# A change to a kernel

A Trainium2 kernel in raw Bass. Each change is traced through the code before it is run; then its result is given, and at the end why.

## The inputs

From the reference program:

~~~python
D_MODEL = 1024
BATCH = 1
SEQ = 512
DEPTH = 1
CHUNK = 64
POOL_WIDTH = D_MODEL // 2
POOL_GROUPS = 4
POOL_GROUP_DIM = POOL_WIDTH // POOL_GROUPS
POOL_WINDOWS = (2, 4, 8, 16)
CONV_WIDTH = D_MODEL // 2
CONV_K = 31
D_FF = 4 * D_MODEL
IN_COLS = POOL_WIDTH + 2 * CONV_WIDTH + 2 * D_MODEL
EPS = 1e-6
DEPTH_2 = 2
N_A_LAYERS = DEPTH_2 // 2
N_B_LAYERS = DEPTH_2 - N_A_LAYERS
A_HEADS = 8
A_DK = 128
A_DV = 128
A_CONV = 4
A_CHUNK = 64
A_QK = A_HEADS * A_DK
A_V = A_HEADS * A_DV
A_IN = 2 * A_QK + 2 * A_V + 2 * A_HEADS
B_HEADS = 16
B_KV_HEADS = 4
B_GROUP = B_HEADS // B_KV_HEADS
B_DH = 64
B_WINDOW = 128
B_BLOCK = 128
FFN_DIM = 2816
FFN_CONV = 3
_drawn_inputs = setup_inputs
def setup_inputs(seed=0):
    out = dict(first_inputs(seed))
    for name, value in second_inputs(seed + 1).items():
        if name != "x":
            out[name + "_2"] = value
    return out
def setup_inputs(seed=0):
    import zlib
    import numpy as np
    out = dict(_drawn_inputs(seed))
    spreads = {}
    factors = {'conv_ln_b': 5.376,
     'a_onorm_2': 3.128,
     'kv_norm_2': 4.917,
     'kv_b_2': 5.575,
     'b_norm_2': 8.0,
     'b_b_q_2': 8.0,
     'b_b_o_2': 14.699,
     'f_conv_b_2': 4.492,
     'b_sinks_2': 8.0}
    for name, (base, spread) in spreads.items():
        noise = np.random.default_rng([zlib.crc32(name.encode()), seed]).standard_normal(out[name].shape)
        drawn = base * np.exp(spread * noise) if base else spread * noise
        out[name] = __import__('jax').numpy.asarray(drawn.astype(out[name].dtype))
    for name, factor in factors.items():
        out[name] = (out[name] * factor).astype(out[name].dtype)
    return out
~~~

## The kernel

This version passes the check below. Parts that the changes do not touch are left out, as marked.

~~~python
from contextlib import ExitStack
import numpy as np
import concourse.bass as bass
from concourse import mybir
from concourse.alu_op_type import AluOpType as ALU
ACT = mybir.ActivationFunctionType
F32 = mybir.dt.float32
F32R = mybir.dt.float32r
P = 128
T = 512
NCH = T // P
D = 1024
# ... lines 13 to 17 left out
HEADS = 8
SLOTS = 4
LEAD = 2
# ... lines 21 to 28 left out
U_MLP = U_WO + 8
U_DELTA = U_MLP + 64
U_AOUT = U_DELTA + 32
# ... lines 32 to 60 left out
def build(nc, io):
    with ExitStack() as ctx:
# ... lines 63 to 67 left out
        for tag, squared, split in (("n0", 8, 8), ("ln", 4, 4), ("post0", 8, 0), ("n1", 8, 8), ("post1", 8, 0),
# ... lines 69 to 76 left out
            so_far["hi"] += split
# ... lines 78 to 88 left out
        def S(name):
            name = shared(name)[0]
            if name not in sems:
                sems[name] = ctx.enter_context(nc.semaphore(name))
            return sems[name]
        X = sb("X", KT * T)
        pairA = (sb("A_hi", KT * T, F32R), sb("A_lo", KT * T, F32R))
        pairB = (sb("B_hi", KT * T, F32R), sb("B_lo", KT * T, F32R))
        Y = sb("Y", KT * T)
        raw = sb("w_raw", SLOTS * 1024)
        w_hi = sb("w_hi", SLOTS * 1024, F32R)
        w_lo = sb("w_lo", SLOTS * 1024, F32R)
        par = sb("par", NPAR)
        half = sb("half", 8 + 96 + 22 * 3 + 22)
        cst = sb("cst", NCONST)
        ones = sb("ones", P)
        mhalf = sb("mhalf", 2 * NCH)
        R = sb("R", T)
        SQ = sb("SQ", 2 * T)
        SS = sb("SS", T)
        tok = sb("tok", 64)
        NSCR = 10260
        scr = sb("scr", NSCR)
        small = sb("small", 48 + KT * 16)
        rowp, tailw = small[:, 0:48], small[:, 48:48 + KT * 16]
        pw = (sb("pw_hi", 512, F32R), sb("pw_lo", 512, F32R))
        ps = [ctx.enter_context(nc.psum_tensor(f"ps{b}", [P, 512], F32)) for b in range(8)]
        def par_col(name, k=0):
            c = _cols[name][0] + k
            return par[:, c:c + 1] if isinstance(c, int) else par[:, bass.ds(c, 1)]
        def tile(buf, m, n=1):
            return buf[:, m * T:(m + n) * T] if isinstance(m, int) else buf[:, bass.ds(m * T, n * T)]
        ident = cst[:, C_ID:C_ID + P]
        tri = cst[:, C_TRI:C_TRI + P]
        TW = (pw[0][:, 0:KT * 16], pw[1][:, 0:KT * 16])
        o = 0
        def carve(n):
            nonlocal o
            o += n
            assert o <= NSCR, (o, NSCR)
            return scr[:, o - n:o]
        SG = carve(16 * T)
        UPW = T + 16
        VATH = carve(2 * T)
        VA, TH = VATH[:, 0:T], VATH[:, T:2 * T]
        TG = carve(2 * T)
        UP = [X[:, 4 * T + 2 * UPW:4 * T + 3 * UPW], VATH[:, 0:UPW], SQ[:, 0:UPW], Y[:, 4 * (T + CONV_K - 1) + T:4 * (T + CONV_K - 1) + T + UPW]]
        pwraw = SG[:, 0:512]
        PO = [SG[:, (8 + g) * T:(9 + g) * T] for g in range(4)]
        VPW = T + CONV_K - 1
        VP = Y[:, 0:4 * VPW]
        CTMP = Y[:, 4 * VPW + T:4 * VPW + 3 * T]
        CV = X[:, 0:4 * T]
        PAB = [X[:, 4 * T:4 * T + UPW], X[:, 4 * T + UPW:4 * T + 2 * UPW]]
        HS = [tile(Y, m) for m in range(4)] + [tile(X, m) for m in range(4, 8)]
        MS = SG[:, 0:2 * T]
        assert 4 * VPW + 3 * T <= KT * T
        block = ctx.enter_context(nc.Block())
        CREDIT = {"o_lo": 1, "t_lo": 1, "d_o1": 4, "d_o2": 1}
        for s in range(SLOTS):
            CREDIT[f"unit_done{s}"] = 1
            CREDIT[f"evac{s}"] = 1
        for name in ("mlp_sq", "gate_th"):
            CREDIT[name] = 4
        def count(name, n):
            return n + CREDIT.get(name, 0) + shared(name)[1]
        def credit(eng, *names):
            for name in names:
                eng.sem_inc(S(name), CREDIT[name])
        def rnd(base, i):
            assert base % SLOTS == 0
            return base // SLOTS + i
        def split_hi(act, r, s):
            act.wait_ge(S(f"raw_in{s}"), 16 * (r + 1))
            act.wait_ge(S(f"unit_done{s}"), count(f"unit_done{s}", r))
            c = slice(s * 1024, (s + 1) * 1024)
            nc.scalar.activation(w_hi[:, c], raw[:, c], ACT.Copy).then_inc(S(f"w_hi{s}"), 1)
        def split_lo(dve, r, s):
            dve.wait_ge(S(f"w_hi{s}"), count(f"w_hi{s}", r + 1))
# ... lines 168 to 180 stand in the diff
            pe.wait_ge(S(f"w_hi{s}"), count(f"w_hi{s}", r + 1))
            pe.wait_ge(S(f"w_lo{s}"), count(f"w_lo{s}", r + 1))
            pe.wait_ge(S(f"evac{(s + 2) % SLOTS}"), count(f"evac{(s + 2) % SLOTS}", r + 1 if s >= 2 else r))
        def blocks(pe, bank, s, pair, first, n, at=0, wait=None):
            for k in range(n):
                if wait:
                    wait(k)
                c = slice(s * 1024 + (at + k) * P, s * 1024 + (at + k + 1) * P)
                hi, lo = tile(pair[0], first + k), tile(pair[1], first + k)
                pe.matmul(ps[bank][:], w_hi[:, c], hi, start=k == 0, stop=False)
                pe.matmul(ps[bank][:], w_hi[:, c], lo, start=False, stop=False)
                last = pe.matmul(ps[bank][:], w_lo[:, c], hi, start=False, stop=k == n - 1)
            return last
        def part_blocks(pe, bank, s, pair, first, end, total=KT, wait=None):
            for k in range(first, end):
                if wait:
                    wait(k)
                c = slice(s * 1024 + k * P, s * 1024 + (k + 1) * P)
                hi, lo = tile(pair[0], k), tile(pair[1], k)
                pe.matmul(ps[bank][:], w_hi[:, c], hi, start=k == 0, stop=False)
                pe.matmul(ps[bank][:], w_hi[:, c], lo, start=False, stop=False)
                last = pe.matmul(ps[bank][:], w_lo[:, c], hi, start=False, stop=k == total - 1)
            return last
        def two_units(pe, r, pair, wait, late, n=KT):
            for s in range(2):
                unit_wait(pe, r, s)
                part_blocks(pe, s, s, pair, 0, n - late, n, wait)
            for s in range(2):
                part_blocks(pe, s, s, pair, n - late, n, n, wait).then_inc(S(f"unit_done{s}"), 1)
        def open_bank(s, spare):
            return s if s < 2 else spare + s - 2
        def open_segment(pe, r, s, pair, first, end, wait, spare):
            if first == 0:
                pe.wait_ge(S(f"w_hi{s}"), count(f"w_hi{s}", r + 1))
                pe.wait_ge(S(f"w_lo{s}"), count(f"w_lo{s}", r + 1))
                if s < 2:
                    pe.wait_ge(S(f"evac{s + 2}"), count(f"evac{s + 2}", r))
            last = part_blocks(pe, open_bank(s, spare), s, pair, first, end, KT, wait)
            if end == KT:
                last.then_inc(S(f"unit_done{s}"), 1)
        def open_hi(pe, r, s, pair, k, spare):
            if k == 0:
                pe.wait_ge(S(f"w_hi{s}"), count(f"w_hi{s}", r + 1))
                pe.wait_ge(S(f"w_lo{s}"), count(f"w_lo{s}", r + 1))
                if s < 2:
                    pe.wait_ge(S(f"evac{s + 2}"), count(f"evac{s + 2}", r))
            c = slice(s * 1024 + k * P, s * 1024 + (k + 1) * P)
            out = ps[open_bank(s, spare)][:]
            pe.matmul(out, w_hi[:, c], tile(pair[0], k), start=k == 0, stop=False)
            pe.matmul(out, w_lo[:, c], tile(pair[0], k), start=False, stop=False)
        def open_lo(pe, s, pair, k, spare):
            c = slice(s * 1024 + k * P, s * 1024 + (k + 1) * P)
            last = pe.matmul(ps[open_bank(s, spare)][:], w_hi[:, c], tile(pair[1], k), start=False, stop=k == KT - 1)
            if k == KT - 1:
                last.then_inc(S(f"unit_done{s}"), 1)
        def open_row(pe, tag):
            pe.wait_ge(S(tag + "_rt"), count(tag + "_rt", 1))
            spread(pe, tok[:, NCH:2 * NCH], 3).then_inc(S(tag + "_row"), 1)
        def open_loaded(pe, r, pair, tag, spare):
            wait = pair_wait(tag)(pe)
            for q in range(4):
                for s in range(q):
                    open_segment(pe, r, s, pair, 2 * q, 2 * q + 2, wait, spare)
                if q < 3:
                    open_segment(pe, r, q, pair, 0, 2 * q + 2, wait, spare)
            token_sums(pe, tag, KT, 2)
            open_segment(pe, r, 3, pair, 0, KT - 2, wait, spare)
            pe.wait_ge(S("cst_in"), count("cst_in", 16))
            open_row(pe, tag)
            open_segment(pe, r, 3, pair, KT - 2, KT, wait, spare)
        def open_by_tile(pe, r, pair, tag, spare):
            wait = pair_wait(tag)(pe)
            for k in range(KT):
# ... lines 254 to 261 left out
        def open_late(pe, r, pair, tag, spare, late=2):
            wait = pair_wait(tag)(pe)
            for s in range(3):
# ... lines 265 to 267 left out
                elif s == 2:
# ... lines 269 to 273 left out
        def unit_after_opening(pe, r, s, pair):
            pe.wait_ge(S(f"w_hi{s}"), count(f"w_hi{s}", r + 1))
            pe.wait_ge(S(f"w_lo{s}"), count(f"w_lo{s}", r + 1))
# ... lines 277 to 295 left out
        def norm_lo(dve, tag, g, pair, m):
            dve.wait_ge(S(tag + "_hi"), count(tag + "_hi", m + 1))
            nc.vector.scalar_tensor_tensor(out=tile(pair[1], m), in0=tile(X, m), scalar=par_col(g, m),
                                           in1=tile(pair[0], m).bitcast(F32), op0=ALU.mult, op1=ALU.subtract)\
# ... lines 300 to 376 left out
        HC = HEADS * NCH
# ... lines 378 to 380 left out
        NEA = carve(HEADS)
# ... lines 382 to 385 left out
        gc_rows = nc.dram_tensor("gc_rows", (HEADS, T), F32, kind="Internal").ap()
# ... lines 387 to 437 left out
        def delta_pe(pe, h, more):
            at = head_count(h)
            r = rnd(U_DELTA, h + 1)
            def out_part(s, first, end):
                if first == 0:
                    pe.wait_ge(S(f"w_hi{s}"), count(f"w_hi{s}", rnd(U_AOUT, 0) + 1))
                    pe.wait_ge(S(f"w_lo{s}"), count(f"w_lo{s}", rnd(U_AOUT, 0) + 1))
# ... lines 445 to 448 left out
            def part(s, first, n):
                if not more:
# ... lines 451 to 458 left out
            def fill(l, second):
                n = 2 * l + 4 + second
                part(n // KT, n % KT, 1)
# ... lines 462 to 471 left out
            part(0, 0, 2)
            pe.wait_ge(S("zeros"), count("zeros", ZEROS))
            for i in range(2):
# ... lines 475 to 478 left out
                part(0, 2 + 2 * i, 2)
# ... lines 480 to 562 left out
            for c in range(NCH):
# ... lines 564 to 575 left out
                if more:
                    part(2, 2 + c, 1)
                elif c:
# ... lines 579 to 583 left out
            if more:
                part(2, 6, 2)
                token_major_kq(pe, head_count(h + 1))
                part(3, 0, 3)
# ... lines 588 to 594 left out
            if more:
                part(3, 3, 5)
# ... lines 597 to 600 left out
        def conv_c0(act, h, k):
            act.wait_ge(S(f"evac{k}"), count(f"evac{k}", rnd(U_DELTA, h) + 1))
            nc.scalar.activation(AC[k % 2], AU[k % 2][:, APAD:APAD + T], ACT.Copy,
                                 scale=half[:, bass.ds(8 + (k * 8 + h) * 4 + 3, 1)]).then_inc(S("d_c0"), 1)
        def conv_tanh(act, h, k):
# ... lines 606 to 608 left out
            else:
                act.wait_ge(S(f"evac{k}"), count(f"evac{k}", rnd(U_DELTA, h) + 1))
# ... lines 611 to 634 left out
        def delta_act(act, h, more):
            at = head_count(h)
            a = nc.scalar
            r = rnd(U_DELTA, h + 1)
# ... lines 639 to 651 left out
            if more:
# ... lines 653 to 656 left out
            for l in range(1, 6):
                for i in range(2):
# ... lines 659 to 662 left out
                    else:
                        for b in range(2):
                            half_ = slice(64 * b, 64 * b + 64)
                            a.activation(two(TTF[:, 2 * i * P:2 * (i + 1) * P])[half_, :, half_],
                                         two(ps[6 + i][:, 0:P])[half_], ACT.Copy).then_inc(S("d_ttc"), 1)
                if more:
                    if l == 1:
                        conv_c0(act, h + 1, 0)
                    elif l == 2:
                        act.wait_ge(S("d_la"), at("d_la", 5))
                        decay_start(act, h + 1)
                    elif l == 3:
                        ahead(act, split_hi, r, 2)
                    elif l == 4:
                        decay_end(act, h + 1)
                    else:
                        conv_c0(act, h + 1, 1)
                        conv_tanh(act, h + 1, 0)
            for i in range(2):
                act.wait_ge(S("d_pw"), at("d_pw", i + 1))
                a.activation(WT[:, 2 * i * P:2 * (i + 1) * P], ps[4 + i][:, 0:2 * P], ACT.Copy, scale=-1.0)\
                    .then_inc(S("d_wt"), 1)
            if more:
                ahead(act, split_hi, r, 3)
                conv_tanh(act, h + 1, 1)
            else:
                for k in range(2):
                    ahead(act, split_hi, rnd(U_AOUT, 0), k)
            token_squares(act, at, "d_osq", "d_po", 1, 6, SUMO, SQO)
            if more:
                conv_c0(act, h + 1, 2)
            act.wait_ge(S("d_orow"), at("d_orow", 1))
            token_scale(act, "d_o1", KG, 6, lambda c: TK[:, 28 + c:29 + c])
            if more:
                kq_squares(act, head_count(h + 1))
                conv_tanh(act, h + 1, 2)
            act.wait_ge(S("d_o2"), at("d_o2", 1))
            a.activation(tile(pairB[0], h), O2, ACT.Copy).then_inc(S("o_hi"), 1)
            if more:
                conv_act(act, h + 1, 3)
        def conv_dve(dve, h, k, step, bank=None):
            at = head_count(h)
            v = nc.vector
            if step == 0:
                evacuate(dve, rnd(U_DELTA, h), k, AU[k % 2][:, APAD:APAD + T], 1.0, R[:], bank=bank)
            elif step < 4:
                tap = 3 - step
                if step == 1:
                    dve.wait_ge(S("d_c0"), at("d_c0", k + 1))
                else:
                    dve.wait_ge(S("d_tap"), at("d_tap", 3 * k + step - 1))
                v.scalar_tensor_tensor(out=AC[k % 2], in0=AU[k % 2][:, tap:tap + T],
                                       scalar=half[:, bass.ds(8 + (k * 8 + h) * 4 + tap, 1)],
                                       in1=AC[k % 2], op0=ALU.mult, op1=ALU.add).then_inc(S("d_tap"), 1)
            else:
                dve.wait_ge(S("d_th"), at("d_th", k + 1))
                out = [KQv[:, :, 1, :], KQv[:, :, 0, :], v3(VT)][k]
                v.scalar_tensor_tensor(out=out, in0=v3(AT[k % 2]), scalar=1.0, in1=v3(AC[k % 2]),
                                       op0=ALU.add, op1=ALU.mult).then_inc(S("d_qkv"), 1)
        def decay_mask(dve, h):
            dve.wait_ge(S("d_eg"), head_count(h)("d_eg", 1))
            nc.vector.tensor_tensor(v3(DT), v3(DT), over_chunks(cst[:, C_NEG:C_NEG + P]), ALU.add)\
                .then_inc(S("d_mask"), 1)
        def kq_scales(dve, h):
            at = head_count(h)
            v = nc.vector
            dve.wait_ge(S("d_sq"), at("d_sq", NCH))
            v.tensor_scalar(TK[:, 4:8], SUMK, EPS, None, ALU.add).then_inc(S("d_s1"), 1)
            dve.wait_ge(S("d_s1"), at("d_s1", 1))
            v.reciprocal(TK[:, 0:4], TK[:, 4:8]).then_inc(S("d_s1"), 1)
            dve.wait_ge(S("d_s1"), at("d_s1", 2))
            v.tensor_tensor(TK[:, 16:20], TK[:, 0:4], head_col(BETA, h, 0, 4), ALU.mult).then_inc(S("d_s1"), 1)
            dve.wait_ge(S("d_s1"), at("d_s1", 3))
            v.tensor_tensor(TK[:, 20:24], TK[:, 16:20], head_col(EKD, h, 0, 4), ALU.mult).then_inc(S("d_s1"), 1)
        def delta_dve(dve, h, more):
            at = head_count(h)
            v = nc.vector
            r = rnd(U_DELTA, h + 1)
            def conv(k, *steps):
# ... lines 742 to 750 stand in the diff
                g = ps[4 - c // 2][:, (c % 2) * 256:(c % 2 + 1) * 256].rearrange("p (n t) -> p n t", n=2)
                v.scalar_tensor_tensor(out=LAv[:, c, :, :], in0=g, scalar=TK[:, 16 + c:17 + c],
                                       in1=chunk(DT, c).unsqueeze(1).broadcast_to([P, 2, P]),
                                       op0=ALU.mult, op1=ALU.mult).then_inc(S("d_la"), 1)
                if c % 2:
                    i = c // 2
                    x = two(pair64(XB, i))
                    dve.wait_ge(S("d_la"), at("d_la", c + 1))
                    for b in range(2):
                        half_ = slice(64 * b, 64 * b + 64)
                        v.tensor_tensor(x[half_], LAv[half_, 2 * i:2 * i + 2, 0, half_],
                                        twice(level(0))[half_], ALU.mult).then_inc(S("d_x"), 1)
                    dve.wait_ge(S("d_x"), at("d_x", 2 * i + 2))
                    v.tensor_tensor(two(pair64(TTC, i)), twice(ident64), x, ALU.subtract).then_inc(S("d_tt"), 1)
            dve.wait_ge(S("d_th"), at("d_th", 4))
            v.scalar_tensor_tensor(out=GT, in0=AT[1], scalar=1.0, in1=AC[1], op0=ALU.add, op1=ALU.mult)\
                .then_inc(S("d_gate"), 1)
            v.tensor_tensor(v3(QD), KQv[:, :, 1, :], v3(EG), ALU.mult).then_inc(S("d_la"), 1)
            for l in range(1, 7):
                for i in range(2):
                    dve.wait_ge(S("d_px"), at("d_px", 2 * l - 1 + i))
                    if l < 6:
                        v.tensor_tensor(two(pair64(XB, i)), two(ps[4 + i][:, 0:P]), twice(level(l)), ALU.mult)\
# ... lines 774 to 782 stand in the diff
                elif l == 4:
# ... lines 784 to 790 stand in the diff
                    if l < 6:
                        t = columns(pair64(TC, i), l, 0)
                        v.tensor_tensor(t, t, columns(ps[6 + i][:, 0:P], l, 0), ALU.subtract).then_inc(S("d_tt"), 1)
# ... lines 794 to 815 stand in the diff
                if c < NCH - 1:
                    dve.wait_ge(S("d_ps"), at("d_ps", c + 1))
                    add = ps[2][:, (c % 2 + 1) * P:(c % 2 + 2) * P]
                    if c == 0:
                        v.tensor_copy(ST[1], add).then_inc(S("d_s"), 1)
                    else:
                        dve.wait_ge(S("d_s"), at("d_s", c))
                        v.scalar_tensor_tensor(out=ST[(c + 1) % 2], in0=ST[c % 2], scalar=head_col(EGL, h, c),
                                               in1=add, op0=ALU.mult, op1=ALU.add).then_inc(S("d_s"), 1)
                if c == 0:
                    conv(1, 1)
                elif c == 1:
                    dve.wait_ge(S("d_la"), at("d_la", 5))
                    conv(0, 4)
                elif c == 2:
                    conv(1, 2)
                else:
# ... lines 833 to 841 stand in the diff
            v.scalar_tensor_tensor(out=TK[:, 12:16], in0=SUMO, scalar=1.0 / P, in1=TK[:, 8:12],
                                   op0=ALU.mult, op1=ALU.add).then_inc(S("d_oms"), 1)
            conv(2, 1, 2, 3)
            if more:
                kq_scales(dve, h + 1)
            dve.wait_ge(S("d_ro"), at("d_ro", 1))
            dve.wait_ge(S("o_lo"), at("o_lo", 0))
            v.scalar_tensor_tensor(out=O2, in0=ps[7][:], scalar=par_col("onorm"), in1=GT,
                                   op0=ALU.mult, op1=ALU.mult).then_inc(S("d_o2"), 1)
# ... lines 851 to 860 stand in the diff
            nc.gpsimd.tensor_tensor(tile(pairB[1], h), O2, tile(pairB[0], h).bitcast(F32), ALU.subtract)\
                .then_inc(S("o_lo"), 1)
        def evacuate(dve, r, k, out, scalar, in1, op1=ALU.mult, op0=ALU.mult, bank=None):
            evac_wait(dve, r, k)
            return nc.vector.scalar_tensor_tensor(out=out, in0=ps[k % 2 if bank is None else bank][:], scalar=scalar, in1=in1,
                                                  op0=op0, op1=op1).then_inc(S(f"evac{k}"), 1)
        def residual_pe(pe, base, pair, wait, n=KT, late=2, begun=False, closing=False):
            if begun:
                for s in range(2):
                    part_blocks(pe, s, s, pair, n - late, n, n, wait).then_inc(S(f"unit_done{s}"), 1)
            else:
                two_units(pe, rnd(base, 0), pair, wait, late, n)
            for i in range(2):
                for s in range(0 if i else 2, SLOTS - (closing and i)):
                    unit(pe, rnd(base, i), s, pair, n)
        def residual_act(act, base, tag, g, pair, end=False, opened=False):
            for i in range(2):
                for k in range(SLOTS):
                    m, r = 4 * i + k, rnd(base, i)
                    if opened and m < LEAD:
                        ahead(act, split_hi, r, k + LEAD)
                    elif not (end and m >= KT - LEAD or opened and m < SLOTS):
                        ahead(act, split_hi, r, k)
                    act.wait_ge(S(f"evac{k}"), count(f"evac{k}", r + 1))
                    if g:
                        nc.scalar.activation(tile(pair[0], m), tile(X, m), ACT.Copy, scale=par_col(g, m))\
                            .then_inc(S(tag + "_hi"), 1)
                    square(act, tag, m, tile(X, m))
        def residual_dve(dve, base, tag, g, pair, bias=None, end=False, opened=False):
            for i in range(2):
                for k in range(SLOTS):
                    m, r = 4 * i + k, rnd(base, i)
                    if not (end and m >= KT - LEAD or opened and m < SLOTS):
                        ahead(dve, split_lo, r, k)
                    evacuate(dve, r, k, tile(X, m), par_col(bias, m) if bias else 0.0, tile(X, m), ALU.add, ALU.add,
                             bank=open_bank(k, 4) if opened and i == 0 else k % 2)
                    if opened and m < LEAD:
                        ahead(dve, split_lo, r, k + LEAD)
                    if g and m:
                        norm_lo(dve, tag, g, pair, m - 1)
            if g:
                norm_lo(dve, tag, g, pair, KT - 1)
        FU = [AU[0][:, 0:T + FPAD], AU[1][:, 0:T + FPAD]]
        FC = AC
        FT = AT[0]
        PR = [KQ[:, 0:T], KQ[:, T:2 * T]]
        def ffn_bases(base):
            first = 0
            for n in MID_GROUPS:
                yield base, base + 2 * n, first, n
                base, first = base + 2 * n + 8, first + n
        def hidden_rounds(eng, base, first, n, one_round, opened=1):
            start = 0
            if first == 0:
                one_round(0, True)
                start = opened
            with eng.Fori(start, n // 2) as i:
                one_round(i, False)
        def ffn_pe(pe, L, base, inpair, mid, ntag, end=False):
            t = f"f{L}"
            for up, down, first, n in ffn_bases(base):
                def one_round(i, begin):
                    if begin:
                        open_late(pe, rnd(up, i), inpair, ntag, 4)
                        for s in range(SLOTS):
                            (unit_after_opening if s < 2 else unit)(pe, rnd(up, 1), s, inpair)
                        return
                    for s in range(SLOTS):
                        unit(pe, rnd(up, i), s, inpair)
                hidden_rounds(pe, up, first, n, one_round, opened=2)
                def wait_mid(k):
                    pe.wait_ge(S(t + "_hi"), count(t + "_hi", first + k + 1))
                    pe.wait_ge(S(t + "_lo"), count(t + "_lo", first + k + 1))
# ... lines 934 to 940 left out
        def ffn_act(act, L, base, mid, ntag, next_tag, next_g, next_pair, end=False):
            t = f"f{L}"
            for up, down, first, n in ffn_bases(base):
# ... lines 944 to 971 left out
                if first + n < 22:
                    with act.Fori(0, 2) as i:
# ... lines 974 to 977 left out
        def ffn_dve(dve, L, base, mid, ntag, next_tag, next_g, next_pair, end=False):
# ... lines 979 to 991 left out
            for up, down, first, n in ffn_bases(base):
# ... lines 993 to 1023 left out
                if first + n < 22:
                    with dve.Fori(0, 2) as i:
# ... lines 1026 to 1031 left out
        def ffn_pool(pool, L, base, mid):
            t = f"f{L}"
            for up, down, first, n in ffn_bases(base):
                with pool.Fori(0, n // 2) as i:
                    for j in range(2):
                        pool.wait_ge(S(t + "_hi"), count(t + "_hi", first + 2 * i + j + 1))
                        nc.gpsimd.tensor_tensor(tile(mid[1], 2 * i + j), PR[j],
                                                    tile(mid[0], 2 * i + j).bitcast(F32), ALU.subtract)\
# ... lines 1040 to 1095 left out
        def attention_pe(pe):
# ... lines 1097 to 1106 left out
            def part(m, first, end):
# ... lines 1108 to 1123 left out
            part(1, 0, 2)
            pe.wait_ge(S("v_t"), count("v_t", 2))
            scores_pe(pe, 0, 0)
            part(1, 2, 5)
            scores_pe(pe, 0, 1)
            part(1, 5, KT)
            part(2, 0, 2)
            for t in range(KT):
# ... lines 1132 to 1134 left out
                part(t + 2, cuts[0], cuts[1])
# ... lines 1136 to 1138 left out
                part(t + 2, cuts[1], cuts[2])
                transpose_pe(pe, t, 1)
                part(t + 2, cuts[2], cuts[3])
# ... lines 1142 to 1190 left out
        def attention_dve(dve):
# ... lines 1192 to 1251 left out
            def output_lo(t):
                dve.wait_ge(S("t_hi"), count("t_hi", t + 1))
                v.tensor_tensor(tile(pairA[1], t), ps[6 + t % 2][:], tile(pairA[0], t).bitcast(F32), ALU.subtract)\
# ... lines 1255 to 1265 left out
            for t in range(KT):
                more = t < KT - 1
                if more:
# ... lines 1269 to 1273 left out
                if more:
# ... lines 1275 to 1283 left out
        def second_block_pe(pe):
            wait_na = pair_wait("na")(pe)
            for k in range(KT):
                pe.wait_ge(S("na_hi"), count("na_hi", k + 1))
                for s in range(2):
                    open_hi(pe, rnd(U_DELTA, 0), s, pairA, k, 4)
# ... lines 1290 to 1292 left out
                c = slice(k * 16, (k + 1) * 16)
# ... lines 1294 to 1301 left out
            open_segment(pe, rnd(U_DELTA, 0), 2, pairA, 0, 3, wait_na, 4)
# ... lines 1303 to 1306 left out
            open_segment(pe, rnd(U_DELTA, 0), 2, pairA, 3, 6, wait_na, 4)
            open_row(pe, "na")
            open_segment(pe, rnd(U_DELTA, 0), 2, pairA, 6, KT, wait_na, 4)
            open_segment(pe, rnd(U_DELTA, 0), 3, pairA, 0, KT, wait_na, 4)
# ... lines 1311 to 1316 left out
            for s in range(2, SLOTS):
                pe.wait_ge(S(f"evac{s}"), count(f"evac{s}", rnd(U_DELTA, 0) + 1))
# ... lines 1319 to 1321 left out
            for h in range(HEADS - 1):
                delta_pe(pe, h, True)
            delta_pe(pe, HEADS - 1, False)
# ... lines 1325 to 1332 left out
        def second_block_act(act):
# ... lines 1334 to 1336 left out
            for k in range(2):
                ahead(act, split_hi, rnd(U_DELTA, 0), k)
            norm_act(act, "na", "a_norm", pairA, lambda e, m: e.wait_ge(S("x2"), count("x2", m + 1)))
            for k in range(2, SLOTS):
                ahead(act, split_hi, rnd(U_DELTA, 0), k)
# ... lines 1342 to 1368 left out
            with act.Fori(0, HEADS - 1) as h:
                delta_act(act, h, True)
            delta_act(act, HEADS - 1, False)
# ... lines 1372 to 1374 left out
            ffn_act(act, 1, U_FFN1, pairA, "n_f1", "fin", None, None, end=True)
        def second_block_dve(dve):
            v = nc.vector
            for u in AU:
                v.memset(u[:, 0:APAD], 0.0).then_inc(S("zeros"), 1)
            v.memset(TTF, 0.0).then_inc(S("zeros"), 1)
            levels = cst[64:P, C_LVL:C_LVL + 6 * P].rearrange("p (l b t) -> p l b t", l=6, b=2)
            v.tensor_copy(levels[:, :, 0, :], levels[:, :, 1, :]).then_inc(S("zeros"), 1)
            for b in range(2):
                half_ = slice(64 * b, 64 * b + 64)
                v.tensor_copy(ident64[half_], ident[half_, half_]).then_inc(S("zeros"), 1)
            dve.wait_ge(S("tail"), count("tail", 1))
            v.tensor_copy(DT[0:16, :], ps[6][0:16, :]).then_inc(S("tail_copy"), 1)
            token_mean(dve, "na", 2, D)
            for k in range(1, SLOTS):
                ahead(dve, split_lo, rnd(U_DELTA, 0), k)
            def hc(ap):
                return ap.rearrange("p (h c) -> p h c", c=NCH)
            dve.wait_ge(S("na_rt"), count("na_rt", 1))
            dve.wait_ge(S("tail_tok"), count("tail_tok", 1))
            for c in range(NCH):
                v.tensor_scalar(BA[:, c * 16:(c + 1) * 16], ps[6][:, c * 16:(c + 1) * 16],
                                tok[:, NCH + c:NCH + c + 1], None, ALU.mult).then_inc(S("g_v"), 1)
            dve.wait_ge(S("g_v"), count("g_v", 4))
            v.tensor_copy(hc(BETA), BAv[:, 0:8, :]).then_inc(S("g_v"), 1)
            v.tensor_tensor(hc(G), BAv[:, 8:16, :], rowp[:, 8:16].unsqueeze(2).broadcast_to([P, HEADS, NCH]),
                            ALU.add).then_inc(S("g_v"), 1)
            dve.wait_ge(S("g_v"), count("g_v", 6))
            v.scalar_tensor_tensor(out=Z1, in0=G, scalar=-1.0, in1=G, op0=ALU.mult, op1=ALU.max)\
                .then_inc(S("g_z"), 1)
            def conv0(k, *steps):
                for step in steps:
                    conv_dve(dve, 0, k, step, bank=open_bank(k, 4))
            dve.wait_ge(S("zeros"), count("zeros", ZEROS))
            dve.wait_ge(S("na_R"), count("na_R", 1))
            conv0(0, 0)
            conv0(1, 0)
            dve.wait_ge(S("g_act"), count("g_act", 4))
            v.scalar_tensor_tensor(out=Z1, in0=G, scalar=0.0, in1=Z2, op0=ALU.max, op1=ALU.add)\
                .then_inc(S("g_v"), 1)
            v.tensor_scalar(BETA, BETA, 0.5, 0.5, ALU.mult, ALU.add).then_inc(S("g_v"), 1)
            dve.wait_ge(S("g_v"), count("g_v", 8))
            v.tensor_tensor(hc(Z2), hc(Z1), NEA.unsqueeze(2).broadcast_to([P, HEADS, NCH]), ALU.mult)\
                .then_inc(S("g_v"), 1)
            dve.wait_ge(S("g_v"), count("g_v", 9))
            v.tensor_scalar(G, Z2, -1.0, None, ALU.mult).then_inc(S("g_tok"), 1)
            conv0(0, 1, 2, 3)
            conv0(0, 4)
            conv0(1, 1, 2, 3)
            conv0(1, 4)
            conv0(2, 0)
            dve.wait_ge(S("d_qkv"), count("d_qkv", 2))
            evacuate(dve, rnd(U_DELTA, 0), 3, AC[1], 0.5, R[:], bank=open_bank(3, 4))
            dve.wait_ge(S("g_sum"), count("g_sum", 2))
            dve.wait_ge(S("g_done"), count("g_done", 3))
            v.tensor_tensor(EKD, ps[6][:, 128:128 + HC], NGC, ALU.add).then_inc(S("ekd_sub"), 1)
            conv0(2, 1, 2, 3, 4)
            dve.wait_ge(S("g_done"), count("g_done", 4))
            decay_mask(dve, 0)
            kq_scales(dve, 0)
            with dve.Fori(0, HEADS - 1) as h:
                delta_dve(dve, h, True)
            delta_dve(dve, HEADS - 1, False)
            residual_dve(dve, U_AOUT, "nf0", "f_norm0", pairA, opened=True)
            ffn_dve(dve, 0, U_FFN0, pairB, "nf0", "kv", "kv_norm", pairA)
            attention_dve(dve)
            ffn_dve(dve, 1, U_FFN1, pairA, "n_f1", "fin", None, None, end=True)
            token_mean(dve, "fin", 4, D)
            dve.wait_ge(S("fin_row"), count("fin_row", 1))
            dve.wait_ge(S("fin_sq"), count("fin_sq", 8))
            for m in range(KT):
                v.scalar_tensor_tensor(out=tile(X, m), in0=tile(X, m), scalar=par_col("final", m), in1=ps[5][:],
                                           op0=ALU.mult, op1=ALU.mult).then_inc(S("final"), 1)
# ... lines 1448 to 1455 stand in the diff
            sum_squares(pool, "kv", KT)
            token_rsqrt(pool, "kv")
            sum_squares(pool, "n_f1", KT)
            token_rsqrt(pool, "n_f1")
            ffn_pool(pool, 1, U_FFN1, pairA)
            sum_squares(pool, "fin", KT)
            token_rsqrt(pool, "fin")
        @block.sync
        def _(sp):
            sp.dma_start(par[:], io["par"]).then_inc(S("par_in"), 16)
            for q in range(SLOTS):
                sp.dma_start(tile(X, 2 * q, 2), io["xT"][:, 2 * q * T:2 * (q + 1) * T]).then_inc(S(f"x_in{q}"), 16)
                sp.dma_start(raw[:, q * 1024:(q + 1) * 1024], io["ws"][q]).then_inc(S(f"raw_in{q}"), 16)
            sp.dma_start(cst[:], io["cst"]).then_inc(S("cst_in"), 16)
            sp.dma_start(rowp, io["row"].broadcast_to([P, 48])).then_inc(S("row_in"), 16)
            sp.dma_start(tailw, io["tail"]).then_inc(S("row_in"), 16)
            sp.dma_start(pwraw, io["pw"]).then_inc(S("pw_in"), 16)
            with sp.Fori(1, U_END // SLOTS) as r:
                for s in range(SLOTS):
                    sp.wait_ge(S(f"w_lo{s}"), count(f"w_lo{s}", r))
                    sp.dma_start(raw[:, s * 1024:(s + 1) * 1024],
                                 io["ws"][bass.ds(r * SLOTS + s, 1)].rearrange("a p n -> p (a n)"))\
                        .then_inc(S(f"raw_in{s}"), 16)
            for m in range(0, KT, 2):
                sp.wait_ge(S("final"), count("final", m + 2))
                sp.dma_start(io["out"][:, m * T:(m + 2) * T], tile(X, m, 2)).then_inc(S("out"), 16)
            sp.wait_ge(S("out"), 16 * (KT // 2))
        @block.tensor
        def _(pe):
            credit(pe, *(f"unit_done{s}" for s in range(SLOTS)))
            pe.wait_ge(S("const"), count("const", 2))
            def glu_round(i, first):
                if first:
                    open_loaded(pe, rnd(U_GLU, i), pairA, "n0", 6)
                    return
                for s in range(SLOTS):
                    (unit_after_opening if s < 2 else unit)(pe, rnd(U_GLU, i), s, pairA)
            glu_round(0, True)
            glu_round(1, False)
            for s in range(SLOTS):
                unit(pe, rnd(U_POOL, 0), s, pairA)
            def gate_round(i):
                for s in range(SLOTS):
                    unit(pe, rnd(U_GATE, i), s, pairA)
            def mix(g):
                pe.wait_ge(S("pooled_lo"), count("pooled_lo", g + 1))
                if g > 1:
                    pe.wait_ge(S("mixed_lo"), count("mixed_lo", g - 1))
                c = slice(g * P, (g + 1) * P)
                hi, lo = tile(pairB[0], g), tile(pairB[1], g)
                b = 2 + g % 2
                pe.matmul(ps[b][:], pw[0][:, c], hi, start=True, stop=False)
                pe.matmul(ps[b][:], pw[0][:, c], lo, start=False, stop=False)
                pe.matmul(ps[b][:], pw[1][:, c], hi, start=False, stop=True).then_inc(S("mix_done"), 1)
            gate_round(0)
            gate_round(1)
            pe.wait_ge(S("pw_hi"), count("pw_hi", 1))
            pe.wait_ge(S("pw_lo"), count("pw_lo", 1))
            mix(0)
            mix(1)
            gate_round(2)
            mix(2)
            mix(3)
            gate_round(3)
            def branch(s, half_, first, wait=None):
                return blocks(pe, s % 2 + 2 * half_, s, pairB, first, 4, 4 * half_, wait=wait)
            for j in range(4):
                pe.wait_ge(S("conv_out"), count("conv_out", j + 1))
                last = pe.matmul(ps[4][:], ones[:], tile(CV, j), start=j == 0, stop=j == 3)
            last.then_inc(S("ln_mean"), 1)
            pe.wait_ge(S("mixed_lo"), count("mixed_lo", 4))
            for s in range(SLOTS):
# ... lines 1528 to 1537 left out
            for k in range(4):
                pair_wait("ln")(pe)(k)
                for s in range(2):
                    for half_ in range(2):
                        c = slice(s * 1024 + (4 * half_ + k) * P, s * 1024 + (4 * half_ + k + 1) * P)
                        hi, lo = tile(pairB[0], k), tile(pairB[1], k)
                        out = ps[s + 2 * half_][:]
                        pe.matmul(out, w_hi[:, c], hi, start=k == 0, stop=False)
                        pe.matmul(out, w_hi[:, c], lo, start=False, stop=False)
                        last = pe.matmul(out, w_lo[:, c], hi, start=False, stop=k == 3)
# ... lines 1548 to 1573 left out
            with pe.Fori(1, 3) as g:
# ... lines 1575 to 1580 left out
        def _(act):
# ... lines 1582 to 1622 left out
            for i in range(4):
                for k in range(SLOTS):
# ... lines 1625 to 1630 left out
                    elif i > 1 and k == 0:
# ... lines 1632 to 1704 left out
            with act.Fori(1, 3) as g:
# ... lines 1706 to 1709 left out
        def _(dve):
# ... lines 1711 to 1767 left out
            def split_ahead(u):
                if u + LEAD not in POOL_SPLIT_UNITS:
                    split_lo(dve, (u + LEAD) // SLOTS, (u + LEAD) % SLOTS)
            glu_round(0, True)
            dve.wait_ge(S("pw_hi"), count("pw_hi", 1))
            v.tensor_tensor(pw[1][:], pwraw, pw[0][:].bitcast(F32), ALU.subtract).then_inc(S("pw_lo"), 1)
# ... lines 1774 to 1781 left out
            def mixed_lo(g):
                dve.wait_ge(S("mixed_hi"), count("mixed_hi", g + 1))
                v.scalar_tensor_tensor(out=tile(pairB[1], 4 + g), in0=ps[2 + g % 2][:], scalar=par_col("pool_scale", g),
                                       in1=tile(pairB[0], 4 + g).bitcast(F32), op0=ALU.mult, op1=ALU.subtract)\
# ... lines 1786 to 1819 left out
            def ln_lo(j):
                dve.wait_ge(S("ln_hi"), count("ln_hi", j + 1))
                v.tensor_tensor(tile(pairB[1], j), tile(CV, j), tile(pairB[0], j).bitcast(F32), ALU.subtract)\
# ... lines 1823 to 1898 left out
            with dve.Fori(1, 3) as g:
# ... lines 1900 to 1902 left out
            v.tensor_tensor(TW[1], tailw, TW[0].bitcast(F32), ALU.subtract).then_inc(S("pw_lo"), 1)
# ... lines 1904 to 1910 left out
            ahead(dve, split_lo, rnd(U_DELTA, 0), 0)
            second_block_dve(dve)
        @block.gpsimd
        def _(pool):
# ... lines 1915 to 1922 left out
            for g, window in enumerate(POOL_WINDOWS):
# ... lines 1924 to 1946 left out
                g_.tensor_tensor(PO[g], dst[:, 16:UPW], u[:, 16:UPW], ALU.subtract).then_inc(S("pooled"), 1)
                pool.wait_ge(S("pooled"), count("pooled", g + 1))
            for g in range(4):
                pool.wait_ge(S("pooled_hi"), count("pooled_hi", g + 1))
                g_.tensor_tensor(tile(pairB[1], g), PO[g], tile(pairB[0], g).bitcast(F32), ALU.subtract)\
                    .then_inc(S("pooled_lo"), 1)
            for u in POOL_SPLIT_UNITS:
                r, s = u // SLOTS, u % SLOTS
                pool.wait_ge(S(f"w_hi{s}"), count(f"w_hi{s}", r + 1))
                c = slice(s * 1024, (s + 1) * 1024)
                g_.tensor_tensor(w_lo[:, c], raw[:, c], w_hi[:, c].bitcast(F32), ALU.subtract)\
                    .then_inc(S(f"w_lo{s}"), 1)
            sum_squares(pool, "ln", 4)
            token_rsqrt(pool, "ln")
            def lo_part(tag, m, src, dst, ready=None):
                pool.wait_ge(S(tag + "_hi"), count(tag + "_hi", ready if ready is not None else m + 1))
                g_.tensor_tensor(tile(dst[1], m), src, tile(dst[0], m).bitcast(F32), ALU.subtract)\
# ... lines 1964 to 1970 left out
            with pool.Fori(0, 4) as g:
# ... lines 1972 to 1979 left out
def _pack(inp):
# ... lines 1981 to 2006 left out
    for h in range(HEADS):
        for part in range(4):
            put(_blocks(a_in, 0, 8, 8 * part + h))
# ... lines 2010 to 2088 left out
~~~

## The check

Each version is built for the chip and then run in the instruction-level simulator with its race detector on. The run must end, and the outputs must be finite and agree with the reference within bounds. A version can fail by a data race, a semaphore race, a deadlock, NaN or inf, wrong values, a read of memory that it has not written, or a refusal by the build. The simulator fills memory that was never written with NaN and refuses most reads of bytes that still belong to an earlier tile.

## Change 1, to the kernel above

~~~diff
--- before.py
+++ after.py
@@ -168,13 +168,11 @@
             c = slice(s * 1024, (s + 1) * 1024)
             nc.vector.tensor_tensor(w_lo[:, c], raw[:, c], w_hi[:, c].bitcast(F32), ALU.subtract)\
                 .then_inc(S(f"w_lo{s}"), 1)
-        def split_lo_half(dve, r, s, part):
-            if part == 0:
-                dve.wait_ge(S(f"w_hi{s}"), count(f"w_hi{s}", r + 1))
-            c = slice(s * 1024 + part * 512, s * 1024 + (part + 1) * 512)
-            last = nc.vector.tensor_tensor(w_lo[:, c], raw[:, c], w_hi[:, c].bitcast(F32), ALU.subtract)
-            if part:
-                last.then_inc(S(f"w_lo{s}"), 1)
+        def split_lo_pool(pool, r, s):
+            pool.wait_ge(S(f"w_hi{s}"), count(f"w_hi{s}", r + 1))
+            c = slice(s * 1024, (s + 1) * 1024)
+            nc.gpsimd.tensor_tensor(w_lo[:, c], raw[:, c], w_hi[:, c].bitcast(F32), ALU.subtract)\
+                .then_inc(S(f"w_lo{s}"), 1)
         def ahead(eng, split, r, k):
             split(eng, r + (k + LEAD) // SLOTS, (k + LEAD) % SLOTS)
         def unit_wait(pe, r, s):
@@ -742,9 +740,6 @@
                 if more:
                     for step in steps:
                         conv_dve(dve, h + 1, k, step)
-            def split(k, part):
-                if more:
-                    split_lo_half(dve, r + (k + LEAD) // SLOTS, (k + LEAD) % SLOTS, part)
             dve.wait_ge(S("d_gram"), at("d_gram", 1))
             for c in range(NCH):
                 dve.wait_ge(S("d_dt"), at("d_dt", c + 1))
@@ -774,9 +769,7 @@
                             .then_inc(S("d_x"), 1)
                     else:
                         v.tensor_copy(pair64(XB, 2 + i)[64:P], ps[4 + i][64:P, 0:P]).then_inc(S("d_x"), 1)
-                if l == 1:
-                    split(0, 0)
-                elif l == 2:
+                if l == 2:
                     conv(0, 0)
                 elif l == 3:
                     conv(0, 1)
@@ -784,7 +777,7 @@
                     conv(0, 2)
                 elif l == 5:
                     conv(0, 3)
-                else:
+                elif l == 6:
                     conv(1, 0)
                 for i in range(2):
                     dve.wait_ge(S("d_pt"), at("d_pt", 2 * l - 1 + i))
@@ -794,22 +787,13 @@
                     else:
                         v.tensor_scalar(two(TTF[:, 2 * i * P:2 * (i + 1) * P])[0:64, :, 64:P],
                                         two(ps[6 + i][:, 0:P])[0:64], -1.0, None, ALU.mult).then_inc(S("d_tt"), 1)
-                if l == 1:
-                    split(0, 1)
-                elif l == 2:
-                    split(1, 0)
-                elif l == 3:
-                    split(1, 1)
+                if l == 3:
                     dve.wait_ge(S("d_sq"), at("d_sq", 2 * NCH))
                     v.tensor_scalar(TK[:, 8:12], SUMQ, EPS, EPS * P, ALU.add, ALU.mult)\
                         .then_inc(S("d_sq_eps"), 1)
                 elif l == 4:
                     if more:
                         decay_mask(dve, h + 1)
-                elif l == 5:
-                    split(2, 0)
-                else:
-                    split(2, 1)
             for c in range(NCH):
                 dve.wait_ge(S("d_pv"), at("d_pv", c + 1))
                 v.tensor_copy(VN[c % 2], ps[3 + 4 * (c % 2)][:, 0:P]).then_inc(S("d_vn"), 1)
@@ -833,9 +817,7 @@
                     conv(1, 3)
                 if c < 2 and not more:
                     ahead(dve, split_lo, rnd(U_AOUT, 0), c)
-            split(3, 0)
             conv(1, 4)
-            split(3, 1)
             conv(2, 0)
             dve.wait_ge(S("d_osq"), at("d_osq", NCH))
             dve.wait_ge(S("d_sq_eps"), at("d_sq_eps", 1))
@@ -851,10 +833,14 @@
             conv(2, 4)
             if more:
                 evacuate(dve, r, 3, AC[1], 0.5, R[:])
-        def delta_pool(pool, h):
+        def delta_pool(pool, h, more):
             at = head_count(h)
+            r = rnd(U_DELTA, h + 1)
             pool.wait_ge(S("d_s1"), at("d_s1", 1))
             nc.gpsimd.tensor_tensor(TK[:, 24:28], TK[:, 4:8], mhalf[:, 4:8], ALU.pow).then_inc(S("d_sqk"), 1)
+            if more:
+                for k in range(SLOTS):
+                    ahead(pool, split_lo_pool, r, k)
             pool.wait_ge(S("d_oms"), at("d_oms", 1))
             nc.gpsimd.tensor_tensor(TK[:, 28:32], TK[:, 12:16], mhalf[:, 0:4], ALU.pow).then_inc(S("d_orow"), 1)
             pool.wait_ge(S("o_hi"), at("o_hi", 1))
@@ -1448,8 +1434,9 @@
         def second_block_pool(pool):
             sum_squares(pool, "na", KT)
             token_rsqrt(pool, "na")
-            with pool.Fori(0, HEADS) as h:
-                delta_pool(pool, h)
+            with pool.Fori(0, HEADS - 1) as h:
+                delta_pool(pool, h, True)
+            delta_pool(pool, HEADS - 1, False)
             sum_squares(pool, "nf0", KT)
             token_rsqrt(pool, "nf0")
             ffn_pool(pool, 0, U_FFN0, pairB)
~~~

### Trace

1. Hunks, in order.
 - `split_lo_half` (DVE, half a slot at a time) is replaced by `split_lo_pool`, a whole slot on GpSimd. It touches `raw`, `w_hi`, `w_lo`, and the semaphores `w_hi{s}` and `w_lo{s}`.
 - `delta_dve` loses its local `split`, its calls at l = 1, 2, 3, 5, 6 and its two calls after the chunk loop. The middle branch becomes `elif l == 6: conv(1, 0)`.
 - `delta_pool` gains `more`, `r`, and four `ahead(pool, split_lo_pool, r, k)` between `d_sqk` and the wait on `d_oms`.
 - `second_block_pool` runs heads 0..6 in a `Fori` and peels off head 7.

2. Coverage of units. Write r0 = rnd(U_DELTA, 0). Before the loop, DVE does `ahead(..., 0)` and then k = 1..3, so slots 2 and 3 of r0 and slots 0 and 1 of r0+1.
 - Head 0 on Pool has r = r0+1: k = 0, 1 give slots 2, 3 of r0+1; k = 2, 3 give slots 0, 1 of r0+2.
 - Head 3 gives slots 2, 3 of r0+4 and slots 0, 1 of r0+5.
 - Head 6 gives slots 2, 3 of r0+7 and slots 0, 1 of r0+8. As U_AOUT = U_DELTA + 32, r0+8 is the first output round.
 - Head 7 keeps `ahead(dve, split_lo, rnd(U_AOUT, 0), c)` for c = 0, 1, which is slots 2, 3 of r0+8.

 No unit is missed or done twice, and every `w_lo{s}` count stays as it was.

3. Is the new operation legal? Its operands are SBUF only, with F32R output and `.bitcast(F32)` input. The `POOL_SPLIT_UNITS` loop issues the same subtraction on `g_`. The Trainium skill's GPSIMD reference bars only PSUM here, and none is touched. Column slices are static; only the waits use h. For head 7, h is an int, and `tile` and `rnd` take ints.

4. Are `w_lo` writes ordered with readers? Pool waits `w_hi{s}` at r+1. ACT's `split_hi` increments that after waiting `raw_in{s}` at 16*(r+1) and `unit_done{s}` for round r. So the raw data has landed and PE has finished reading the slot's previous `w_lo`. PE waits `w_lo{s}` before its matmuls, and SP waits `w_lo{s}` before reloading raw. ACT's raw read precedes `w_hi`, hence Pool's increment, hence the reload. That chain closes both memory directions.

5. Can Pool and DVE increments of one `w_lo{s}` be confused? Take slot 2: DVE increments for r0, Pool for r0+1. Pool's needs `w_hi2` at r0+2, which needs `unit_done2` for r0, which PE posts only after waiting DVE's `w_lo2`. At the hand-back, DVE's slot 2 of r0+8 waits `w_hi2`, which likewise follows PE's use of Pool's r0+7 result. Slots 0 and 1 return to DVE in `residual_dve` through the same cycle. Increments are serialised.

6. Does Pool's fixed order create a cycle? In head h, Pool first waits `d_s1` at 1. For h = 0 that comes from the `kq_scales(dve, 0)` before the loop, otherwise from the end of the previous `delta_dve`, before `d_o2`. It posts `d_sqk` before any split, so consumers of `d_sqk` are not held.
 - Slots 2, 3 of r need ACT's k = 0, 1 splits. These sit in unprinted ACT lines, likely around `if more:` ahead of the l loop; the printed later calls are k = 2 and k = 3.
 - Slot 0 of r+1 needs ACT's split at l == 3, which needs `unit_done0` for r. PE's `part(0, 0, 2)`, two more pairs, then `fill(1, ·)` with n = 6, 7 finish unit 0 at l = 1.
 - Slot 1 of r+1 needs the ACT split after `d_wt`, and unit 1 ends at `fill(5, 1)`, n = 15.

 ACT makes that last split before `token_squares` and before waiting `d_orow`, so Pool reaches `d_oms` without needing anything ACT does after `d_orow`.

7. The other side of that loop: DVE's `d_oms` is after `conv(2, 0)` only in program order, and `conv(2, 0)` evacuates unit 2 of r. PE's unit 2 needs `w_lo2` of r, Pool's first split, available early. SP at iteration r+1 waits `w_lo0` and `w_lo1` for rounds through r, both produced in the previous head, so raw slots 0 and 1 of r+1 arrive. For slots 2, 3 it waits on Pool's k = 0, 1, which precede k = 2, 3. No wait points backwards.

8. Waits removed from DVE: `w_hi2` at l = 1, `w_hi3` at l = 2, `w_hi0` at l = 5, `w_hi1` after the chunk loop. Did any guard other accesses?
 - `conv(0, 0)` writes `AU[0]`. Its last ACT reader is the previous head's `conv_c0(h, 2)`, and DVE waited `d_c0` for k = 2 in that head's `conv(2, 1)`.
 - `conv(1, 0)` writes `AU[1]`; its `d_c0` was waited similarly.
 - `conv(0, 4)` at c == 1 waits `d_th` at 1, which ACT posts in l == 5, later than the l == 3 split that `w_hi0` witnessed.
 - `conv(1, 4)` waits `d_th` at 2, which ACT posts after the k = 3 split. That wait is stronger than the removed one.

9. Did removed DVE work separate dependent DVE instructions? The VectorE page warns that the drain does not make a same-engine read-after-write safe. `conv(1, 3)` then `conv(1, 4)` now lie closer: `conv(1, 4)` reads `AC[1]` after `d_th` at 2. The `conv_tanh` body is unprinted, but it has to read the finished `AC[1]` for `AT[1]`, so `d_th` follows the last tap. `conv(0, 1..3)` wait `d_c0` or `d_tap`. The l loop's updates wait `d_px` and `d_pt` from PE. `TK[:, 8:12]` is guarded by `d_sq` and `d_sq_eps`.

10. Did PE lean on `w_lo` as proof of DVE progress? `part(2, ...)` and `part(3, ...)` come after PE has consumed products of DVE's final l steps, later than l = 1 and l = 3, where those slots used to be split. Slot 0's and 1's old witnesses lie in the previous head. The printed `unit_wait` takes `evac` for the shared bank; the body of `part` is unprinted.

11. Leftover names: every printed `split(` call in `delta_dve` is gone and `r` is still used by `evacuate(dve, r, 3, ...)`. Another user of `split_lo_half` in omitted lines is not shown.

12. Forecast. No fault was found. The riskiest new access is Pool's write of `w_lo` while PE may still read the slot; `act.wait_ge(S(f"unit_done{s}"), ...)` ahead of `w_hi` closes it. The remaining doubt is a hidden wait in ACT or PE. The version should pass.

Verdict before the run: it passes the check (chance of passing: 85 in 100).

### Result

The version passed the check. It also gave the right result on a Trainium2 chip.

## Why change 1 passed

A near version deadlocked:

~~~text
DeadlockException: Deadlock detected!
simulate(): machine quiescent with 11 timeline(s) still parked — deadlock:
  Core 0: PE waits for DVE, DVE waits for PE.
  The program has branches, so an instruction said to be still to come may never run.
  Core 0: PE is stuck at I-3263 (EventSemaphore, just before kernel.py:485): d_tt (Sem163) is 2 and must be >= 3. DVE I-13381 (TensorTensor, kernel.py:759) adds 1 on each pass of its loop, and DVE is stuck in that loop at I-13415; 27 more instructions would add to it.
[cut]
~~~

From that version to this one:

~~~diff
--- before.py
+++ after.py
@@ -778,5 +778,5 @@
                 elif l == 5:
                     conv(0, 3)
-                else:
+                elif l == 6:
                     conv(1, 0)
                 for i in range(2):
~~~

The easiest place to break is the `if`/`elif` chain inside `for l in range(1, 7)`. With `if l == 1: split(0, 0)` gone, a bare `else:` would take l = 1 as well as l = 6; `elif l == 6:` keeps `conv(1, 0)` at l = 6 only.

`conv(1, 0)` evacuates unit 1 of the next head. PE finishes that unit piecemeal: `fill` computes `n = 2 * l + 4 + second`, and unit 1's last block, n = 15, is `fill(5, 1)`. By l = 6 it is there; at l = 1 it is not.

The near version differs only in that `else:`. Its message says `d_tt` is 2 and must be >= 3. In head 0 the two `twice(ident64), x, ALU.subtract` instructions give 2; the third increment is the l = 1 update after `d_pt`, which DVE issues after the chain. DVE is stuck in the loop at I-13415, likely the wait inside `evacuate` for unit 1, while PE needs that third increment before it can go on. The body of `evac_wait` is not printed, so that pair is likely rather than named.

The rule comes from the code: a consumer must not wait for work its producer issues only after the consumer's next increment.

The moved splits hold too: Pool waits `w_hi{s}`, which ACT posts only after `unit_done{s}`.

The trace in hindsight. The forecast was right. Steps 4 to 6 decided it and, apart from one index in step 4, stand: `w_hi{s}` follows `unit_done{s}`, and Pool's four splits need nothing that ACT does after `d_orow`.

The trace missed the sharpest risk. Step 1 lists `elif l == 6: conv(1, 0)`, and step 6 even finds that unit 1 ends at `fill(5, 1)`, n = 15, but no step asks what l = 1 would do under `else:`.

Step 7, "both produced in the previous head", is false for head 0: slots 0 and 1 of r0+1 come from DVE's `ahead` with k = 2, 3 before the loop. Step 10's "lie in the previous head" is false for head 0 in the same way.

Step 4's "`unit_done{s}` for round r" is one round too late. `count(f"unit_done{s}", r)` includes a credit of 1, so the wait is met once round r - 1 is done. That is what the step's conclusion about the slot's previous `w_lo` needs.

Steps 6, 9 and 10 rested on left-out ACT and PE lines. The pass settles their doubts about a hidden wait for this run, and the chip result was right.

To carry over. When a branch is deleted from the head of an `if`/`elif`/`else` chain in a loop, list which trips now reach the `else`, and check that each wait there can be met by what its producer has issued by that trip.
